# A change to a kernel

A Trainium2 kernel in raw Bass. Each change is traced through the code before it is run; then its result is given, and at the end why.

## The inputs

From the reference program:

~~~python
D_MODEL = 2048
BATCH = 1
SEQ = 256
DEPTH = 1
MEM_LEN = 256
HEAD_DIM = 64
A_WIDTH = 3 * D_MODEL // 8
A_HEADS = A_WIDTH // HEAD_DIM
A_PATTERNS = ((128, 1), (512, 4), (2048, 16))
B_WIDTH = D_MODEL // 4
B_HEADS = B_WIDTH // HEAD_DIM
BLOCK_Q = 128
C_HEADS = 4
C_VW = 3 * D_MODEL // 8
C_DV = C_VW // C_HEADS
C_DK = C_DV // 2
C_KW = C_HEADS * C_DK
C_GATE_RANK = 16
C_GATE_TAU = 16.0
C_CHUNK = 64
MIX_WIDTH = A_WIDTH + B_WIDTH + C_VW
PROJ_SPLITS = (A_WIDTH, A_WIDTH, A_WIDTH, B_WIDTH, B_WIDTH, B_WIDTH, B_HEADS, C_KW, C_KW, C_VW, C_VW, C_GATE_RANK)
PROJ_WIDTH = sum(PROJ_SPLITS)
CROSS_HEADS = 4
CROSS_DH = 128
CROSS_WIDTH = CROSS_HEADS * CROSS_DH
D_FF = ((8 * D_MODEL // 3 + 127) // 128) * 128
CONV_W = 3
REL_BUCKETS = 32
REL_MAX_DIST = 2048
EPS = 1e-6
NSA_HEADS = 8
NSA_KV_GROUPS = 2
NSA_HPG = NSA_HEADS // NSA_KV_GROUPS
NSA_HEAD_DIM = 128
NSA_WIDTH = NSA_HEADS * NSA_HEAD_DIM
NSA_KV_WIDTH = NSA_KV_GROUPS * NSA_HEAD_DIM
CMP_BLOCK = 32
def setup_inputs(seed=0):
    out = dict(first_inputs(seed))
    for name, value in second_inputs(seed + 1).items():
        if name != "x":
            out[name + "_2"] = value
    return out
def setup_inputs(seed=0):
    import zlib
    import numpy as np
    out = dict(_drawn_inputs(seed))
    spreads = {}
    factors = {'mem_norm': 6.445,
     'f_bias': 46.784,
     'c_gate_b': 3.023,
     'norm_cross': 8.0,
     'conv_b': 5.035,
     'ln1_w_2': 4.812,
     'cmp_pe_k_2': 116.183,
     'cmp_pe_v_2': 97.764,
     'gdn_norm_w_2': 22.223,
     'ln2_w_2': 13.176,
     'ln_f_w_2': 21.877,
     'norm_ffn': 3.702,
     'rel_table_2': 10.739,
     'cmp_w1_k_2': 2.686}
    for name, (base, spread) in spreads.items():
        noise = np.random.default_rng([zlib.crc32(name.encode()), seed]).standard_normal(out[name].shape)
        drawn = base * np.exp(spread * noise) if base else spread * noise
        out[name] = jnp.asarray(drawn.astype(out[name].dtype))
    for name, factor in factors.items():
        out[name] = (out[name] * factor).astype(out[name].dtype)
    return out
~~~

## The kernel

This version passes the check below. Parts that the changes do not touch are left out, as marked.

~~~python
import numpy as np
from contextlib import ExitStack
import concourse.bass as bass
from concourse import mybir
F32 = mybir.dt.float32
F32R = mybir.dt.float32r
ACT = mybir.ActivationFunctionType
ALU = mybir.AluOpType
AX = mybir.AxisListType
P = 128
S = 256
TT = S // P
D = 2048
# ... lines 14 to 17 left out
CH = 512
# ... lines 19 to 38 left out
TOE = 384
# ... lines 40 to 55 left out
def build(nc, t_in, out):
    ctx = ExitStack()
    with ctx:
        def sb(name, shape, dt=F32, c=ctx):
            return c.enter_context(nc.sbuf_tensor(name, shape, dt))
        def sem(name):
            return ctx.enter_context(nc.semaphore(name))
        pe_, act_, dve_ = nc.tensor, nc.scalar, nc.vector
# ... lines 64 to 72 left out
        st = sb("st", [P, 128])
        ones = sb("ones", [P, P])
        eps_c = sb("eps_c", [P, 1])
# ... lines 76 to 87 left out
        at_end = {k: sem(f"{k}_stage") for k in ("pe", "act", "dve")}
        landed = {}
        stages = []
        class Gemm:
            base_item = 0
            base_chunk = 0
            every = []
            unmet = False
# ... lines 96 to 131 left out
            def load(self, e):
                def body(n, first):
                    for j in range(self.ipc):
                        i = self.b + n * self.ipc + j
                        if not (first and self.b + j < RAW):
                            e.wait_ge(lo_ready, i - RAW + 1)
                        elif self.b == 0:
                            x_load(e, j)
                        e.dma_start(w_raw[:, (self.slot(n, j)) % RAW, 0:self.cols(j)],
                                    self.w[bass.ds(n * self.ipc + j, 1), :, 0:self.cols(j)].rearrange(
                                        "a p f -> p (a f)")).then_inc(raw_ready[self.slot(n, j) % RAW], 16)
                self.chunks(e, body)
# ... lines 144 to 149 left out
            def make_hi(self, e, n, j):
# ... lines 151 to 154 left out
                act_.activation(w_hi[:, s % SPL, 0:k], w_raw[:, s % RAW, 0:k], ACT.Copy).then_inc(hi_ready, 1)
# ... lines 156 to 160 left out
            def split(self, e, make, evacuate, epilogue):
                at = Gemm.every.index(self)
                k = "act" if make is Gemm.make_hi else "dve"
                def body(n, first):
                    for j in range(self.ipc):
# ... lines 166 to 171 left out
                        if first and j == 2 and self.norm:
                            if make is Gemm.make_hi:
                                self.norm.root(e, 1)
                            else:
                                self.norm.inverse(e, 1).then_inc(scaled, 1)
# ... lines 177 to 194 left out
            def out_act(self, e, n):
                if self.both_act:
                    e.wait_ge(tile0_done, self.c + n + 1)
                    self.ea(e, n, 0)
                    e.wait_ge(item_done, self.b + (n + 1) * self.ipc)
                    self.ea(e, n, 1)
                elif self.ea:
                    e.wait_ge(tile0_done, self.c + n + 1)
                    self.ea(e, n)
            def out_dve(self, e, n):
                if self.both_act:
                    return
                if not self.ea:
                    e.wait_ge(tile0_done, self.c + n + 1)
                    self.ed(e, n, 0)
                e.wait_ge(item_done, self.b + (n + 1) * self.ipc)
                self.ed(e, n, 1)
            def act(self, e):
                self.split(e, Gemm.make_hi, self.out_act, lambda e, n, part: self.epi.act(e, n, part))
            def dve(self, e):
                self.split(e, Gemm.make_lo, self.out_dve, lambda e, n, part: self.epi.dve(e, n, part))
            def pe_item(self, e, n, j, first):
                hi, lo = self.lhs
                last = self.ipc - 1
# ... lines 219 to 222 left out
                if first and self.lhs_from is not None:
                    base, kt0 = self.lhs_from
                    pairs = (sum(self.kts[:j + 1]) - kt0 + 1) // 2
                    if pairs > 0:
                        e.wait_ge(turned_lo, base + pairs)
                if first and self.hidden_from is not None:
                    base, tiles = self.hidden_from
                    e.wait_ge(ep_lo, base - (-sum(self.kts[:j + 1]) // tiles))
# ... lines 231 to 246 left out
                if j == last and len(self.tiles) == 1:
                    e.sem_inc(tile0_done, 1)
            def pe(self, e):
                def body(n, first):
                    for j in range(self.ipc):
                        self.pe_item(e, n, j, first)
                        if first and ("pe", j) in self.behind:
                            self.behind["pe", j](e)
                        if self.epi and j == 0 and not first:
                            self.epi.pe(e, n - 1)
                    if first and "pe" in self.after_first:
# ... lines 258 to 265 left out
        def rows_to(dst, width=CH, f=ACT.Copy, norm=None):
            def ea(e, n):
                if norm:
                    e.wait_ge(scaled, norm.ready)
                act_.activation(dst[:, 0, bass.ds(n * width, width)], acc[0][:, 0:width], f,
                                scale=norm.inv(0) if norm else 1.0).then_inc(evac[0], 1)
            def ed(e, n, t):
                o = dst[:, t, bass.ds(n * width, width)]
                if norm:
                    dve_.tensor_scalar(o, acc[t][:, 0:width], norm.inv(t), None, ALU.mult).then_inc(evac[t], 1)
# ... lines 276 to 278 left out
        def add_to_x():
            def ed(e, n, t):
                xs = x[:, t, bass.ds(n * CH, CH)]
                dve_.tensor_tensor(xs, acc[t][:], xs, ALU.add).then_inc(evac[t], 1)
            return None, ed
        class Steps:
            unmet = False
            def __init__(self, name, pe=None, act=None, dve=None, parts=1):
                self.name = name
                self.f = {"pe": pe, "act": act, "dve": dve}
                self.parts = parts
            def walk(self, k, e):
                if self.parts > 1 and self.f[k]:
                    yield from self.f[k](e)
                elif self.parts > 1:
                    for _ in range(self.parts):
                        yield
                elif self.f[k]:
                    self.f[k](e)
                    yield
                else:
                    yield
            def run(self, k, e):
                for _ in self.walk(k, e):
                    pass
        fenced = {k: sem(f"{k}_fence") for k in ("pe", "act", "dve")}
        fences = [0]
        class Together:
            def __init__(self, name, gemms, work, slots=None, after=None):
                self.name, self.gemms, self.work = name, gemms, work
                self.unmet = False
# ... lines 310 to 318 left out
                self.after = {i: [i - 1] for i in range(1, len(work))} if after is None else after
                self.order = sorted((q, i, p) for i, s in enumerate(slots) for p, q in enumerate(s))
                ends = [i for q, i, p in self.order if p == work[i].parts - 1]
                self.through = {i: fences[0] + n + 1 for n, i in enumerate(ends)}
                fences[0] += len(work)
            def pieces(self, k, e):
                walks = {}
                for q, i, p in self.order:
                    w = self.work[i]
                    if p == 0:
                        for other in fenced:
                            if other != k and self.after.get(i):
                                e.wait_ge(fenced[other], max(self.through[d] for d in self.after[i]))
                        walks[i] = w.walk(k, e)
                    next(walks[i])
                    if p == w.parts - 1:
                        for _ in walks[i]:
                            pass
                        e.drain().then_inc(fenced[k], 1)
                    yield
# ... lines 339 to 346 stand in the diff
                for q, (g, n, j) in enumerate(items):
                    if k == "pe":
                        g.pe_item(e, n, j, n == 0)
                    else:
# ... lines 351 to 357 stand in the diff
                        if q == 1 and g.norm and k == "dve":
                            g.norm.inverse(e, 1).then_inc(scaled, 1)
                    while done < len(slots) and slots[done] <= q:
                        next(work)
                        done += 1
                if k != "pe":
                    g, n, _ = items[-1]
                    (g.out_act if k == "act" else g.out_dve)(e, n)
                for _ in work:
                    pass
        turned = sem("turned")
        turned_hi = sem("turned_hi")
        turned_lo = sem("turned_lo")
        turns = [0]
        def to_lhs(src, n, hi, lo, kt0=0, gain=None):
            base = turns[0]
            turns[0] += n // 2
            W = len(wk)
            def pe(e):
                for p in range(n // 2):
                    if p >= W:
                        e.wait_ge(turned_lo, base + p - W + 1)
# ... lines 380 to 385 left out
            def act(e):
                for p in range(n // 2):
                    e.wait_ge(turned, base + p + 1)
                    b = wk[p % W]
                    if gain is None:
                        ins = act_.activation(hi[:, kt0 + 2 * p:kt0 + 2 * p + 2, :],
                                              b[:].rearrange("p (c s) -> p c s", c=2), ACT.Copy)
                    else:
                        for i in (2 * p, 2 * p + 1):
                            ins = act_.activation(hi[:, kt0 + i, :], b[:, (i % 2) * S:(i % 2 + 1) * S], ACT.Copy,
                                                  scale=gain[:, i:i + 1])
                    ins.then_inc(turned_hi, 1)
            def dve(e):
                for p in range(n // 2):
                    e.wait_ge(turned_hi, base + p + 1)
                    b = wk[p % W]
                    if gain is None:
                        k = slice(kt0 + 2 * p, kt0 + 2 * p + 2)
                        ins = dve_.tensor_tensor(lo[:, k, :], b[:].rearrange("p (c s) -> p c s", c=2),
                                                 hi[:, k, :].bitcast(F32), ALU.subtract)
                    else:
                        for i in (2 * p, 2 * p + 1):
                            ins = dve_.scalar_tensor_tensor(out=lo[:, kt0 + i, :], in0=b[:, (i % 2) * S:(i % 2 + 1) * S],
                                                            scalar=gain[:, i:i + 1], in1=hi[:, kt0 + i, :].bitcast(F32),
                                                            op0=ALU.mult, op1=ALU.subtract)
                    ins.then_inc(turned_lo, 1)
            return pe, act, dve
        def turn(name, src, n, hi, lo, kt0=0):
            s = Steps(name, *to_lhs(src, n, hi, lo, kt0))
            s.unmet = True
# ... lines 416 to 420 left out
        def to_tiles(pairs, scale=None):
            base = tr_groups[0]
            tr_groups[0] += len(pairs)
            banks = (wk[0], wk[1], wk[2], wk[3])
            def pe(e):
                for i, (src, dst) in enumerate(pairs):
                    if i >= 4:
                        e.wait_ge(tr_out, base + i - 3)
# ... lines 429 to 435 left out
            def act(e):
                for i, (src, dst) in enumerate(pairs):
                    e.wait_ge(tr_done, base + i + 1)
                    bank = banks[i % 4][0:dst.shape[0], 0:S]
                    if len(dst.shape) == 3:
                        bank = bank.rearrange("p (t c) -> p t c", t=TT)
                    act_.activation(dst, bank, ACT.Copy,
                                    scale=1.0 if scale is None else scale[i]).then_inc(tr_out, 1)
                    if i % 4 == 3 or i == len(pairs) - 1:
                        yield
            return pe, act, None, -(-len(pairs) // 4)
        squared = sem("squared")
        scaled = sem("scaled")
        norms = [0]
        class Norm:
            def __init__(self):
                self.base = norms[0]
                norms[0] += TT
                self.ready = self.base + TT
            def inv(self, t):
                c = 64 + self.base + t
                return st[:, c:c + 1]
            def of(self, src, row):
                self.src, self.row = src, row
            def root(self, e, t):
                act_.activation(self.row(t), self.src[:, t, :], ACT.Square, accum_out=st[:, t:t + 1])
                e.drain()
                act_.activation(st[:, 2 + t:3 + t], st[:, t:t + 1], ACT.Sqrt, scale=1.0 / D,
                                bias=eps_c[:]).then_inc(squared, 1)
            def inverse(self, e, t):
                e.wait_ge(squared, self.base + t + 1)
                return dve_.reciprocal(self.inv(t), st[:, 2 + t:3 + t])
        a_gained, a_summed, a_squares, a_scale = [sem(n) for n in (
            "along_gained", "along_summed", "along_squares", "along_second")]
        alongs = [0, 0, 0]
        class Along:
# ... lines 472 to 491 left out
            def squares(self, e, c, at=80):
                if at == 80:
                    self.added(e, c)
                else:
                    e.wait_ge(a_gained, self.gained + c + 1)
                for t in range(TT):
                    col = at + t * 4 + c
                    ins = act_.activation(self.junk[:, t * CH:(t + 1) * CH], self.block(t, c), ACT.Square,
                                          accum_out=st[:, col:col + 1])
                if self.row is not None and at == 80:
                    ins.then_inc(a_squares, 1)
                elif c == self.blocks - 1:
                    ins.then_inc(a_done, 1)
            def gain_x(self, e, c):
                e.wait_ge(a_squares, self.gained + c + 1)
                for t in range(TT):
                    ins = dve_.tensor_tensor(self.block(t, c), self.block(t, c), self.row[:, c * CH:(c + 1) * CH],
                                             ALU.mult)
                ins.then_inc(a_gained, 1)
            def turn(self, e, c):
                if self.row is None:
                    self.added(e, c)
                else:
                    e.wait_ge(a_gained, self.gained + c + 1)
                if c:
                    e.wait_ge(turned_lo, self.base + 2 * c)
# ... lines 518 to 524 left out
            def hi(self, e, c):
                for p in (2 * c, 2 * c + 1):
                    e.wait_ge(turned, self.base + p + 1)
                    for i in (2 * p, 2 * p + 1):
                        ins = act_.activation(h_hi[:, i, :], wk[4 + p % 2][:, (i % 2) * S:(i % 2 + 1) * S], ACT.Copy,
                                              scale=self.gain[:, i:i + 1])
                    ins.then_inc(turned_hi, 1)
            def lo(self, e, c):
                for p in (2 * c, 2 * c + 1):
                    e.wait_ge(turned_hi, self.base + p + 1)
# ... lines 535 to 540 left out
            def summed(self, e, at, to):
                return dve_.tensor_reduce(st[:, to:to + TT], st[:, at:at + TT * 4].rearrange("p (t c) -> p t c", t=TT),
                                          AX.X, ALU.add)
            def root(self, e):
                e.wait_ge(a_summed, self.sums + 1)
                act_.activation(st[:, 98:100], st[:, 96:98], ACT.Sqrt, scale=1.0 / D,
                                bias=eps_c[:]).then_inc(squared, TT)
                if self.row is not None:
                    e.wait_ge(a_scale, self.seconds + 1)
                    act_.activation(st[:, 102:104], st[:, 100:102], ACT.Sqrt, scale=1.0 / D,
                                    bias=eps_c[:]).then_inc(squared, TT)
            def inverse(self, e):
                e.wait_ge(a_done, self.sums + 1)
# ... lines 554 to 556 left out
                ins.then_inc(a_summed, 1)
                one = self.first or self.norm
                e.wait_ge(squared, one.base + TT)
# ... lines 560 to 562 left out
                if self.row is not None:
# ... lines 564 to 566 left out
                    e.sem_inc(a_scale, 1)
                    e.sem_inc(scaled, TT)
                    two = 64 + self.norm.base
                    e.wait_ge(squared, self.norm.base + TT)
# ... lines 571 to 574 left out
                e.sem_inc(scaled, TT)
        a_done = sem("along_squared")
        def norm_to_lhs(name, src, rows, hi, lo, gain, need=None):
            norm = Norm()
            norm.of(src, lambda t: rows[:, t, :])
            base = turns[0]
# ... lines 581 to 585 left out
            def act(e):
                if need:
                    need(e)
                ta(e)
                norm.gemm.make_hi(e, 0, 1)
                norm.root(e, 0)
            def dve(e):
                td(e)
                norm.gemm.make_lo(e, 0, 1)
                norm.inverse(e, 0).then_inc(scaled, 1)
# ... lines 596 to 609 left out
        class Unit:
            def __init__(self, q, k, v, blocks, scale, bias=None, kw=P, extra=None, gate=None, first=True,
                         last=True, part=(0, P), hi=None, lo=None):
# ... lines 613 to 617 left out
                at = 0
# ... lines 619 to 621 left out
        def attention(name, units, L, PT, need=None, needs={}):
# ... lines 623 to 686 left out
            def act(e):
                for i in range(N + 4):
                    if 2 <= i < N + 2:
                        u = units[i - 2]
                        e.wait_ge(p_turned, ub + i - 1)
                        if i >= 4:
                            e.wait_ge(o_done, ub + i - 3)
                        c = sum(len(k_) for _, k_, _ in u.seg) * P
                        act_.activation(PT[0:u.kw, i % 2, 0:c], tb[0:u.kw, 0:c], ACT.Copy).then_inc(p_copied, 1)
                    if i < N:
                        u = units[i]
                        e.wait_ge(s_max, ub + i + 1)
                        for n, (qt, kts, at) in enumerate(u.seg):
                            a = L[:, i % 2, at:at + len(kts) * u.kw]
                            ins = act_.activation(a, a, ACT.Exp, bias=st[:, 16 + 8 * (i % 2) + n:17 + 8 * (i % 2) + n],
                                                  accum_out=st[:, 18 + 8 * (i % 2) + n:19 + 8 * (i % 2) + n])
                        ins.then_inc(s_exp, 1)
                    if i >= 4 and units[i - 4].last:
                        u = units[i - 4]
                        e.wait_ge(o_done, ub + i - 3)
                        act_.activation(u.hi, ov[u.out % 2][u.part[0]:u.part[1], 0:S], ACT.Copy).then_inc(o_hi, 1)
                    yield
# ... lines 709 to 755 left out
        def stage_end(e, k, i, s):
            e.drain().then_inc(at_end[k], 1)
            for other in at_end:
                if other != k and not s.unmet:
                    e.wait_ge(at_end[other], i + 1)
        def bc(ap, n):
            return ap.unsqueeze(1).to_broadcast([ap.shape[0], n, ap.shape[1]])
        def load(e, name, dst, src, after=None):
            if name not in landed:
                landed[name] = sem("in_" + name)
            if after is not None:
                for k in at_end:
                    e.wait_ge(at_end[k], after)
            e.dma_start(dst, src).then_inc(landed[name], 16)
        def got(e, name, loads=1):
            if name not in landed:
                landed[name] = sem("in_" + name)
            e.wait_ge(landed[name], 16 * loads)
        pool_steps = []
        def at(label):
# ... lines 776 to 795 left out
        def toe_pool(e):
# ... lines 797 to 801 left out
            for rows, row in ((row1, tsum[0]), (row2, tsum[1])):
                e.dma_start(rows, row).then_inc(toe_rows, 16)
# ... lines 804 to 806 left out
            for table, rows, heads in ((toe1, row1, A_H), (toe2, row2, N_H)):
                every = bass.AP(tensor=rows.tensor, offset=0, ap=[[0, P], [1, heads * TOE]])
                e.dma_start(table, every).then_inc(toe_dma, 16)
# ... lines 810 to 822 left out
        class Mix:
            norm = Norm()
            blocks = D // CH
            base = turns[0]
            turns[0] += KD // 2
            lhs_from = (base, 0)
        def mix_turn(c):
            def f(e):
                got(e, f"x{c}")
                for p in (2 * c, 2 * c + 1):
                    if p >= len(wk):
                        e.wait_ge(turned_lo, Mix.base + p - len(wk) + 1)
# ... lines 835 to 841 left out
        def mix_hi(c):
            def f(e):
                for p in (2 * c, 2 * c + 1):
                    e.wait_ge(turned, Mix.base + p + 1)
                    for i in (2 * p, 2 * p + 1):
                        ins = act_.activation(h_hi[:, i, :], wk[p % len(wk)][:, (i % 2) * S:(i % 2 + 1) * S], ACT.Copy,
                                              scale=gains[:, 0, i:i + 1])
                    ins.then_inc(turned_hi, 1)
            return f
        def mix_lo(c):
            def f(e):
                for p in (2 * c, 2 * c + 1):
                    e.wait_ge(turned_hi, Mix.base + p + 1)
# ... lines 855 to 884 left out
        def mix_inverses(e):
            for t in range(TT):
                mix.norm.inverse(e, t).then_inc(scaled, 1)
# ... lines 888 to 953 left out
        def small1_act(e):
            got(e, "small1", 4)
            act_.activation(ws1_hi[:], w_s1, ACT.Copy).then_inc(s1_split, 1)
            e.wait_ge(s1_mm, 1)
            for t in range(TT):
                ins = act_.activation(srow[:, t * 24:(t + 1) * 24], wk[0][:, t * 24:(t + 1) * 24], ACT.Copy,
                                      scale=mix.norm.inv(t))
# ... lines 961 to 963 left out
            act_.activation(glt, wk[1][0:C_R, 0:S], ACT.Copy).then_inc(s1_gl, 1)
# ... lines 965 to 968 left out
            act_.activation(la_t, la_t, ACT.Ln, bias=ones[:, 0:1]).then_inc(s1_ln, 1)
# ... lines 970 to 1002 left out
        def toeplitz(e, name, dst, table, heads, at_stage):
            landed[name] = sem("in_" + name)
            for k, sems in (at_stage.items() if isinstance(at_stage, dict) else ((k, at_stage) for k in at_end)):
                if isinstance(at_stage, dict):
                    e.wait_ge(fenced[k], sems)
                else:
                    e.wait_ge(at_end[k], sems)
# ... lines 1010 to 1044 left out
        stages.append(Steps("split_ab", None,
                            lambda e: act_.activation(h_hi[:, 0:10, :], o_ab, ACT.Copy).then_inc(ab_hi, 1),
# ... lines 1047 to 1127 left out
        def gla_act(e):
# ... lines 1129 to 1139 left out
            act_.activation(st[:, 40:48], st[:, 32:40], ACT.Sqrt, scale=1.0 / C_DV, bias=eps_c[:]).then_inc(g_ss, 1)
# ... lines 1141 to 1199 left out
        sq = sb("sq", [P, 4, S], F32, ar)
# ... lines 1201 to 1207 left out
        def stage_rows(f, width, stg, norm):
            def ea(e, n):
                e.wait_ge(scaled, norm.ready)
                act_.activation(stg[:, 0, 0:width], acc[0][:, 0:width], f, scale=norm.inv(0)).then_inc(evac[0], 1)
# ... lines 1212 to 1219 left out
        class Hidden:
            def __init__(self, kind, n, kt0, ct0, tiles, chunk0, bufs):
                self.f_hi, self.f_lo, self.stg, self.sq = bufs
                self.kind, self.kt0, self.ct0, self.tiles, self.chunk0 = kind, kt0, ct0, tiles, chunk0
                self.base = ep_n[0]
                ep_n[0] += n
            def pe(self, e, n):
                i = self.base + n
                for t in range(TT):
                    e.wait_ge(evac[t], self.chunk0 + n + 1)
                if self.base or not isinstance(n, int) or n:
# ... lines 1231 to 1243 left out
            def act(self, e, n, part):
                i, k = self.base + n, self.tiles
                if self.kind == "conv":
                    if part == 0:
                        e.wait_ge(stg_turned, i + 1)
                        for c in range(k):
                            w = self.taps(n, c)
                            ins = act_.activation(cv[:, c, :], wk[1][:, c * S:(c + 1) * S], ACT.Identity,
                                                  scale=w[:, 2:3], bias=w[:, 3:4])
                        ins.then_inc(ep_tap, 1)
                    else:
# ... lines 1255 to 1257 left out
                        act_.activation(self.out(self.f_hi, n), self.sq[:, 0:k, :], ACT.Copy).then_inc(ep_hi, 1)
                elif part == 0:
                    e.wait_ge(stg_turned, i + 1)
                    for b in range(2):
                        act_.activation(self.sq[:, 2 * b:2 * b + 2, :], wk[b][:].rearrange("p (c s) -> p c s", c=2),
                                        ACT.Square)
                    e.drain()
                else:
                    act_.activation(self.out(self.f_hi, n), self.sq[:], ACT.Copy).then_inc(ep_hi, 1)
            def dve(self, e, n, part):
                i, k = self.base + n, self.tiles
                if self.kind == "conv":
# ... lines 1270 to 1280 left out
                    else:
                        e.wait_ge(ep_silu, i + 1)
                        dve_.tensor_tensor(self.sq[:, 0:k, :], cv[:, 0:k, :],
                                           wk[0][:, 0:k * S].rearrange("p (c s) -> p c s", c=k),
                                           ALU.mult).then_inc(ep_mul, 1)
                if part == 1:
                    e.wait_ge(ep_hi, i + 1)
                    kk = k if self.kind == "conv" else 4
                    dve_.tensor_tensor(self.out(self.f_lo, n), self.sq[:, 0:kk, :], self.out(self.f_hi, n).bitcast(F32),
                                       ALU.subtract).then_inc(ep_lo, 1)
        before_up = len(stages)
        pool_steps.append(lambda e: load(e, "cw", cw[:], t_in["conv1"], after=before_up))
        pool_steps.append(lambda e: load(e, "norm_final", row_nf[:], t_in["norm_final"].to_broadcast([P, D])))
        ffn = stages[-1]
        def up(name, kind, kt0, ct0, tiles, f, width=CH, norm=None, first=False):
            g = Gemm(name, lhs, 0, *stage_rows(f, width, stg, norm.norm))
            if first:
                g.follows(norm)
            g.needs = "cw" if first and kind == "conv" else None
            g.epi = Hidden(kind, g.n, kt0, ct0, tiles, g.c, (f_hi, f_lo, stg, sq))
            g.unmet = True
            stages.append(g)
            return g
        def down(name, hidden, tiles):
            g = Gemm(name, flhs, 0, *add_to_x())
            g.hidden_from = (hidden.epi.base, tiles)
            return g
        hidden = up("up_a", "conv", 0, 0, 2, ACT.Copy, norm=ffn, first=True)
        stages.append(down("down_a", hidden, 2))
        hidden = up("up_b", "conv", 0, 22, 2, ACT.Copy, norm=ffn)
# ... lines 1311 to 1330 stand in the diff
        sm = sb("sm", [P, 368], F32, ar2)
        gtt = sb("gtt", [8, 2, S], F32, ar2)
        arg = ExitStack()
        pg = sb("pg", [P, TT, 3072], F32, arg)
        arn = ExitStack()
        p2 = sb("p2", [P, TT, P2_N], F32, arn)
        tt2 = sb("tt2", [P, 16, S], F32, arn)
        lp2 = sb("lp2", [P, 4 * TOE], F32, arn)
        misc = sb("misc", [P, 1024], F32, arn)
        l2 = lp2[:, 0:2 * TOE].rearrange("p (a b) -> p a b", a=2)
        pt2 = lp2[:, 2 * TOE:].rearrange("p (a b) -> p a b", a=2)
        tt2f = tt2[:].rearrange("p a b -> p (a b)")
        final = Along(down_b, gains[:, 4, :], sq[:].rearrange("p a b -> p (a b)"), row_nf)
        ln1 = final
        x_out = sem("x_spilled")
        x_dram = nc.dram_tensor("x_scratch", (P, TT, D), F32, kind="Internal").ap()
        gate_dram = nc.dram_tensor("gate_scratch", (P, TT, 2 * D), F32, kind="Internal").ap()
        rescaled = sem("x_normed")
        def spill_x(e):
# ... lines 1350 to 1353 left out
        spilled = Steps("spill_x", None, x_gone, x_gone)
        win2 = Gemm("win2", lhs, 0, *rows_to(p2, norm=ln1.norm))
        win2.lhs_from = final.lhs_from
        def along_final():
            jobs = []
            for c in range(final.blocks):
# ... lines 1360 to 1367 left out
            def act(e):
                for q, c, part in jobs:
                    if part == 0:
                        final.squares(e, c)
                    elif part == 1:
                        final.squares(e, c, 88)
                    elif part == 2:
                        final.hi(e, c)
                    else:
                        final.root(e)
                    yield
            def dve(e):
                got(e, "norm_final")
                for q, c, part in jobs:
                    if part == 0:
                        final.gain_x(e, c)
                    elif part == 2:
                        final.lo(e, c)
                    elif part == 3:
                        final.inverse(e)
                    yield
            return Steps("along_final", pe, act, dve, len(jobs)), [q for q, c, part in jobs]
        def rescale_dve(e):
            for t in range(TT):
                dve_.tensor_scalar(x[:, t, :], x[:, t, :], final.first.inv(t), None, ALU.mult).then_inc(rescaled, 1)
# ... lines 1393 to 1401 left out
        def small2_pool(e):
            e.wait_ge(turned_lo, final.base + KD // 2)
            load(e, "small2", w_s2, t_in["w_small2"])
            load(e, "small2", pe_t, t_in["pe_t"])
            load(e, "small2", alog, t_in["a_log"].to_broadcast([P, 8]))
            load(e, "small2", dtb, t_in["dt_bias"].to_broadcast([P, 8]))
        pool_steps.append(small2_pool)
# ... lines 1409 to 1445 left out
        def small2_act(e):
            got(e, "small2", 4)
            act_.activation(ws2_hi, w_s2, ACT.Copy).then_inc(s2_split, 1)
            for _ in range(1 + QUARTERS):
                yield
        def small2b_act(e):
            e.wait_ge(s2_cols, 1)
            act_.activation(cols2, wk[4][0:40, 0:S], ACT.Copy).then_inc(s2_colc, 1)
# ... lines 1454 to 1467 left out
            act_.activation(ya, ya, ACT.Ln, bias=ones[:, 0:1]).then_inc(s2_ln, 1)
# ... lines 1469 to 1535 left out
        def flat_dve(e):
# ... lines 1537 to 1539 left out
            for k in range(2):
# ... lines 1541 to 1556 left out
                e.sem_inc(f_hi_s, 1)
            dve_.tensor_copy(flat_lo[:, 2 * FW:2048], lp2[:, 1100:1100 + 2048 - 2 * FW])
            yield
        def flat_act(e):
            for k in range(2):
                e.wait_ge(f_sum, k + 1)
                act_.activation(flat_hi[:, k * FW:(k + 1) * FW], lp2[:, 0:FW], ACT.Copy).then_inc(f_hi_s, 1)
# ... lines 1564 to 1583 left out
        for k, name in enumerate(("cmp_k", "cmp_v")):
            def ed(e, n, t, k=k):
                if t == 0:
                    e.sem_inc(evac[0], 1)
# ... lines 1588 to 1593 left out
        def cmp_act(e):
# ... lines 1595 to 1597 left out
            act_.activation(h_t.rearrange("p k a c -> p (k a c)"), wk[0][:, 0:120], ACT.Copy).then_inc(c_ht, 1)
# ... lines 1599 to 1674 left out
        def conv_act(e):
            got(e, "cw2")
            for i in range(26):
                if i < 24:
                    e.wait_ge(v_tr, i + 1)
                    act_.activation(tg[:, i, :], wk[i % 4][:, 0:S], ACT.Copy, scale=cw2[:, i, 3:4]).then_inc(v_first, 1)
# ... lines 1681 to 1712 left out
        def unit_act(e):
# ... lines 1714 to 1716 left out
            act_.activation(ssn, ssn, ACT.Sqrt, bias=eps_c[:]).then_inc(n_rt, 1)
# ... lines 1718 to 1772 left out
        def delta(b):
# ... lines 1774 to 1825 left out
            def act(e):
                for t in range(TT):
                    for o in range(2):
                        e.wait_ge(d_m, z4 + 2 * t + o + 1)
                        a = AT[t] if o == 0 else LT[t]
                        act_.activation(a, a, ACT.Exp).then_inc(d_x, 1)
                yield
                yield
                for t in range(TT):
                    e.wait_ge(d_lt, z2 + t + 1)
                    act_.activation(LT[t], bank4[2 * t], ACT.Copy).then_inc(d_ltc, 1)
                yield
                for l in range(NL):
                    for t in range(TT):
                        e.wait_ge(d_M, zl + 2 * l + t + 1)
                        act_.activation(MM[t], bank4[t], ACT.Copy).then_inc(d_Mc, 1)
                    yield
                    yield
# ... lines 1844 to 1885 left out
        def state(b):
# ... lines 1887 to 1919 left out
            def act(e):
                e.wait_ge(y_u0, b + 1)
                act_.activation(V0, bank4[0], ACT.Copy).then_inc(y_u0c, 1)
                yield
                e.wait_ge(y_s1, b + 1)
                act_.activation(S1, bank4[2], ACT.Copy).then_inc(y_s1c, 1)
                yield
                e.wait_ge(y_v1, b + 1)
                act_.activation(V1, bank4[4], ACT.Copy).then_inc(y_v1c, 1)
                yield
                e.wait_ge(y_o, 2 * b + 1)
                act_.activation(heads_of(pg, 0, 2048 + 512 * b, 4), bank4[3], ACT.Copy)
                act_.activation(heads_of(pg, 1, 2048 + 512 * b, 4), bank4[0], ACT.Copy).then_inc(y_o, 1)
                yield
            def dve(e):
                e.wait_ge(y_w, b + 1)
                dve_.tensor_scalar(WT, bank4[1], -1.0, None, ALU.mult).then_inc(y_wc, 1)
                yield
                yield
                yield
                e.wait_ge(y_o, 2 * b + 2)
                for j, h in hs:
                    o = pg[:, 1, 2048 + h * P:2048 + (h + 1) * P]
                    dve_.scalar_tensor_tensor(out=o, in0=bank4[5][:, j, :], scalar=expg[:, 8 + h:9 + h], in1=o,
                                              op0=ALU.mult, op1=ALU.add)
                yield
# ... lines 1946 to 1949 left out
        def gate_ea(e, n, t):
            if n >= 2 and t == 0:
                e.wait_ge(gates_out[n % 2], 16 * (n // 2))
            act_.activation(x[:, t, 1024 + (n % 2) * CH:1024 + (n % 2 + 1) * CH], acc[t][:],
                            ACT.Sigmoid, scale=ln1.norm.inv(t)).then_inc(evac[t], 1)
        merge = Gemm("merge", lhs, 0, gate_ea, None)
        merge.both_act = True
        stages.append(Together("gdn+merge", [merge], gdn))
        def gates_pool(e):
            for n in range(merge.n):
                for t in range(TT):
                    e.wait_ge(evac[t], merge.c + n + 1)
                e.dma_start(gate_dram[:, :, n * CH:(n + 1) * CH],
                            x[:, :, 1024 + (n % 2) * CH:1024 + (n % 2 + 1) * CH]).then_inc(gates_out[n % 2], 16)
        pool_steps.append(gates_pool)
        argt.close()
        ob_hi = sb("ob_hi", [P, 8, S], F32R, arg)
        ob_lo = sb("ob_lo", [P, 8, S], F32R, arg)
        gm = sb("gm", [P, TT, 2 * D], F32, arg)
        gn_bc = tri[:, 0, 0:P]
        after_gdn = len(stages)
        def gates_back(e):
            load(e, "gn", gn_bc, t_in["gdn_norm"].to_broadcast([P, P]), after=after_gdn)
            for n in range(merge.n):
                e.wait_ge(gates_out[n % 2], 16 * (n // 2 + 1))
                cols = slice(n * CH, (n + 1) * CH)
                load(e, f"gates{n}", gm[:, :, cols], gate_dram[:, :, cols])
        pool_steps.append(gates_back)
        o_sq, o_rt = sem("delta_squared"), sem("delta_root")
        sso, rto = sm[:, 336:352], sm[:, 352:368]
        def gnorm_act(e):
# ... lines 1981 to 1984 left out
            act_.activation(sso, sso, ACT.Sqrt, scale=1.0 / G_D, bias=eps_c[:]).then_inc(o_rt, 1)
        def gnorm_dve(e):
            got(e, "gn")
# ... lines 1988 to 1992 left out
            dve_.reciprocal(rto, sso)
# ... lines 1994 to 2004 left out
        gnorm = Steps("gnorm", None, gnorm_act, gnorm_dve)
        turn_ob = Steps("turn_ob", *to_lhs(lambda t, i: pg[:, t, 2048 + i * P:2048 + (i + 1) * P], 8, ob_hi, ob_lo))
        def pa_ed(e, n, t):
            if t == 0:
                got(e, f"gates{n}")
            g = gm[:, t, n * CH:(n + 1) * CH]
            dve_.tensor_tensor(g, acc[t][:], g, ALU.mult).then_inc(evac[t], 1)
        def pb_ed(e, n, t):
            if t == 0:
                got(e, f"gates{4 + n}")
            g, a = gm[:, t, D + n * CH:D + (n + 1) * CH], gm[:, t, n * CH:(n + 1) * CH]
# ... lines 2016 to 2018 left out
        stages.append(Together("pa+gnorm", [Gemm("pa", (oa_hi, oa_lo), 0, None, pa_ed)], [gnorm, turn_ob]))
        after_pa = len(stages)
        pool_steps.append(lambda e: load(e, "x_back2", x[:], x_dram, after=after_pa))
        stages.append(Gemm("pb", (ob_hi, ob_lo), 0, None, pb_ed))
        turn_m = turn("turn_m", lambda t, i: gm[:, t, i * P:(i + 1) * P], KD, h_hi, h_lo)
        stages.append(turn_m)
        stages.append(Steps("x_back2", None, None, lambda e: got(e, "x_back2")))
        stages[-1].unmet = True
        stages.append(Gemm("wo", lhs, 0, *add_to_x()))
        stages[-1].lhs_from = turn_m.lhs_from
        stages.append(norm_to_lhs("norm_ln2", x, gm[:, 0, :].rearrange("p (t c) -> p t c", t=TT), h_hi, h_lo, gains[:, 5, :]))
        ln2 = stages[-1]
        arg.close()
        ar2.close()
        before_f2 = len(stages)
        arf = ExitStack()
        f_hi = sb("f2_hi", [P, 32, S], F32R, arf)
        f_lo = sb("f2_lo", [P, 32, S], F32R, arf)
# ... lines 2037 to 2053 stand in the diff
        @block.sync
        def _(e):
            load(e, "ident", ident[:], t_in["ident"])
# ... lines 2057 to 2070 stand in the diff
                stage_end(e, k, i, s)
        @block.tensor
        def _(e):
            program(e, "pe")
        @block.scalar
        def _(e):
            program(e, "act")
        @block.vector
        def _(e):
            program(e, "dve")
def layout(i):
    f = np.float32
    a = {}
    def cols(w, order):
        return np.concatenate([w[:, s:s + n] for s, n in order], axis=1)
    def weights(name, w):
        _, n, kts, width = {s[0]: s for s in gemm_specs()}[name]
        K = sum(kts)
        assert w.shape == (K * P, n * width), (name, w.shape)
# ... lines 2090 to 2103 left out
    first = cols(w, [(qa, 768), (ka, 768), (qb, 512), (kb, 512), (va, 768), (vb, 512), (qc, 384), (kc, 384),
                     (vc, 768), (rc, 768)])
    weights("win", first[:, 0:8 * CH])
    weights("winc", first[:, 8 * CH:])
# ... lines 2108 to 2187 left out
def kernel(**inputs):
# ... lines 2189 to 2192 left out
    t_in = {k: nc.dram_tensor("in_" + k, v.shape, F32, kind="ExternalInput").ap() for k, v in arrays.items()}
# ... lines 2194 to 2197 left out
~~~

## The check

Each version is built for the chip and then run in the instruction-level simulator with its race detector on. The run must end, and the outputs must be finite and agree with the reference within bounds. A version can fail by a data race, a semaphore race, a deadlock, NaN or inf, wrong values, a read of memory that it has not written, or a refusal by the build. The simulator fills memory that was never written with NaN and refuses most reads of bytes that still belong to an earlier tile.

## Change 1, to the kernel above

~~~diff
--- before.py
+++ after.py
@@ -339,8 +339,7 @@
             def run(self, k, e):
                 items = [(g, n, j) for g in self.gemms for n in range(g.n) for j in range(g.ipc)]
                 at = Gemm.every.index(self.gemms[-1])
-                nxt = Gemm.every[at + 1]
-                ahead = items + [(nxt, 0, 0)]
+                ahead = items + [(g, 0, 0) for g in Gemm.every[at + 1:at + 2]]
                 make = Gemm.make_hi if k == "act" else Gemm.make_lo
                 work, done = self.pieces(k, e), 0
                 slots = [q for q, i, p in self.order]
@@ -351,7 +350,7 @@
                         if j == 0 and q:
                             (g0, n0, _) = items[q - 1]
                             (g0.out_act if k == "act" else g0.out_dve)(e, n0)
-                        if q or not g.norm:
+                        if (q or not g.norm) and q + 1 < len(ahead):
                             make(ahead[q + 1][0], e, ahead[q + 1][1], ahead[q + 1][2])
                         if q == 1 and g.norm and k == "act":
                             g.norm.root(e, 1)
@@ -1311,20 +1310,6 @@
         up("up_t", "conv", 20, 42, 1, ACT.Copy, CH // 2, norm=ffn)
         down_b = down("down_b", hidden, 2)
         ar.close()
-        def norm_times(name, row, gain_bc):
-            norm = Norm()
-            norm.of(x, lambda t: row)
-            def act(e):
-                for t in range(TT):
-                    norm.root(e, t)
-            def dve(e):
-                got(e, name)
-                for t in range(TT):
-                    norm.inverse(e, t)
-                    e.drain()
-                    dve_.scalar_tensor_tensor(out=x[:, t, :], in0=x[:, t, :], scalar=norm.inv(t), in1=gain_bc,
-                                              op0=ALU.mult, op1=ALU.mult).then_inc(scaled, 1)
-            return Steps(name, None, act, dve)
         ar2 = ExitStack()
         oa_hi = sb("oa_hi", [P, 8, S], F32R, ar2)
         oa_lo = sb("oa_lo", [P, 8, S], F32R, ar2)
@@ -2037,17 +2022,51 @@
         stg = sb("stg2", [P, TT, CH], F32, arf)
         sq = sb("sq2", [P, 4, S], F32, arf)
         flhs = (f_hi, f_lo)
+        row_out = sb("row_out", [P, D], F32, arf)
+        pool_steps.append(lambda e: load(e, "norm_out", row_out[:], t_in["ln_f"].to_broadcast([P, D]),
+                                         after=before_f2 + 1))
         for half_ in ("a", "b"):
             hidden = up("up2_" + half_, "square", 0, 0, 4, ACT.Relu, norm=ln2, first=half_ == "a")
-            stages.append(down("down2_" + half_, hidden, 4))
-        fin = ExitStack()
-        row_f = sb("row_f", [P, D], F32, fin)
-        gain_f = sb("gain_f", [P, D], F32, fin)
-        pool_steps.append(lambda e: load(e, "norm_out", gain_f[:], t_in["ln_f"].to_broadcast([P, D]),
-                                         after=before_f2))
-        stages.append(norm_times("norm_out", row_f[:], gain_f[:]))
-        OUT = x[:]
-        fin.close()
+            down2 = down("down2_" + half_, hidden, 4)
+            if half_ == "a":
+                stages.append(down2)
+        last = Along(down2, None, sq[:].rearrange("p a b -> p (a b)"), row_out, turns_=False)
+        y_done = [sem("out_left"), sem("out_right")]
+        LEFT = D - CH
+        def out_act(e):
+            for c in range(last.blocks - 1):
+                last.squares(e, c)
+                yield
+            act_.activation(st[:, 110:111], eps_c[:], ACT.Sqrt)
+            yield
+        def out_dve(e):
+            got(e, "norm_out")
+            for c in range(last.blocks - 1):
+                last.gain_x(e, c)
+                yield
+            yield
+        stages.append(Together("down2_b+out", [down2], [Steps("out_blocks", None, out_act, out_dve, last.blocks)],
+                               [8, 16, 24, 30]))
+        stages[-1].unmet = True
+        def end_act(e):
+            last.squares(e, last.blocks - 1)
+            e.wait_ge(a_summed, last.sums + 1)
+            act_.activation(st[:, 98:100], st[:, 96:98], ACT.Sqrt, scale=1.0 / D, bias=eps_c[:]).then_inc(squared, TT)
+            e.wait_ge(scaled, last.first.ready)
+            act_.activation(x[:, 1, 0:LEFT], x[:, 1, 0:LEFT], ACT.Copy, scale=last.first.inv(1)).then_inc(y_done[0], 1)
+        def end_dve(e):
+            e.wait_ge(a_squares, last.gained + last.blocks)
+            last.summed(e, 80, 96).then_inc(a_summed, 1)
+            e.wait_ge(squared, last.first.base + TT)
+            c = 64 + last.first.base
+            dve_.reciprocal(st[:, c:c + TT], st[:, 98:100])
+            e.drain()
+            e.sem_inc(scaled, TT)
+            dve_.tensor_scalar(x[:, 0, 0:LEFT], x[:, 0, 0:LEFT], last.first.inv(0), None, ALU.mult).then_inc(y_done[0], 1)
+            for t in range(TT):
+                dve_.scalar_tensor_tensor(out=x[:, t, LEFT:D], in0=x[:, t, LEFT:D], scalar=last.first.inv(t),
+                                          in1=row_out[:, LEFT:D], op0=ALU.mult, op1=ALU.mult).then_inc(y_done[1], 1)
+        stages.append(Steps("norm_out", None, end_act, end_dve))
         arf.close()
         out_done = sem("out_done")
         block = ctx.enter_context(nc.Block())
@@ -2057,14 +2076,15 @@
             load(e, "gains", gains[:], t_in["gains"])
             for g in Gemm.every:
                 g.load(e)
+            e.wait_ge(y_done[0], TT)
+            e.dma_start(out[:, :, 0:LEFT], x[:, :, 0:LEFT]).then_inc(out_done, 16)
+            e.wait_ge(y_done[1], TT)
+            e.dma_start(out[:, :, LEFT:D], x[:, :, LEFT:D]).then_inc(out_done, 16)
+            e.wait_ge(out_done, 32)
         @block.gpsimd
         def _(e):
             for f in pool_steps:
                 f(e)
-            for k in at_end:
-                e.wait_ge(at_end[k], len(stages))
-            e.dma_start(out, OUT).then_inc(out_done, 16)
-            e.wait_ge(out_done, 16)
         def program(e, k):
             for i, s in enumerate(stages):
                 s.run(k, e)
~~~

### Trace

1. The diff, hunk by hunk.
- `Together.run`: `ahead` becomes `items + [(g, 0, 0) for g in Gemm.every[at + 1:at + 2]]`, and `make` gains the guard `q + 1 < len(ahead)`.
- `norm_times` is deleted.
- The second FFN gains `row_out` ([P, 2048] F32, 8 KiB per partition, in `arf`), loaded under "norm_out" with `after=before_f2 + 1`. `fin`, `row_f` and `gain_f` go.
- `down2_b` moves into a `Together` with `out_blocks` (4 parts, slots 8, 16, 24, 30). `last = Along(...)` uses `sq2` as junk and `st` columns 80 to 87 and 96 to 99.
- A new final stage runs `end_act` and `end_dve`, on `a_squares`, `a_summed`, `squared`, `scaled`, `y_done[0]` and `y_done[1]`.
- The output moves from gpsimd to sync as two DMAs. The three `at_end` waits go with the old one.

2. The guard. `down2_b` is the last Gemm created, so the slice is empty and `len(ahead) == len(items)`. With 4 chunks of 8 items, which the slots suggest (the specs are left out), there are 32. At q=0 item 1 is made if the Gemm has no norm; `down` sets none in the printed lines. At q=14 item 15 is made, at q=30 item 31, and at q=31 the guard skips. Item 0 is the preceding `up2_b`'s work, as before. For an earlier Together the slice has one element, the same list as the old `nxt`. No make is lost.

3. Piece counts. `out_act` yields three times in its loop and once after the dummy Sqrt: 4. `out_dve` yields 3 + 1 = 4. PE has no function and yields `parts` = 4 times. All three agree with `last.blocks` = 4. The normalising of a flat slot list lies in omitted lines 310 to 318, and `turns_` in omitted lines 472 to 491. Neither can be checked, and no fault is inferred from them.

4. Can the pieces deadlock? At q=8 DVE runs `out_dve` for chunk 0, which needs `item_done` for items 0 to 7. Their splits were made by q=6. DVE then makes item 9 and enters `gain_x(0)`, waiting `a_squares >= gained + 1`. ACT at q=8 makes item 9 and runs `squares(0)`, which waits on chunk 0's evacuation, already issued by DVE before its wait. Chunk 1 at q=16 and chunk 2 at q=24 repeat this. After q=31, `out_dve` evacuates chunk 3, and only then does `end_act` need it. If the chunks had fewer items, the final `for _ in work` would still finish the pieces, in the same dependency order per block. No cycle.

5. Is x squared before it is gained? `squares` reads `block(t, c)` for t=0 and 1, and the t=1 instruction increments `a_squares`. `gain_x` waits for it. The Trainium skill says ScalarE's queue is strict FIFO, so the t=0 read precedes that completion. DVE therefore multiplies blocks 0 to 2 after the squares. Block 3 is squared in `end_act` and gained in `end_dve` by `in1=row_out[:, LEFT:D]`. LEFT = 2048 - 512 = 1536, exactly blocks 0 to 2. Each column is gained once.

6. The junk buffer. `sq2` holds 4 x 256 = 1024 floats, and the two junk slices of 512 fill it. Could DVE still read `sq2` for `up2_b`'s last epilogue? That read is `dve_.tensor_tensor(self.out(self.f_lo, n), self.sq[...]...)` with `.then_inc(ep_lo, 1)`. PE waits on `ep_lo` through `hidden_from` before consuming the last hidden tiles, and chunk 0 of `down2_b` contracts all of them. `squares(0)` follows that chunk's evacuation. The suspicion closes on `e.wait_ge(ep_lo, ...)`.

7. `row_out` reuses old space. `norm_to_lhs("norm_ln2", ..., gm...)` leaves root(1) to the first Gemm after it: `if first and j == 2 and self.norm: ... self.norm.root(e, 1)`. That writes the old `gm` bytes during stage index `before_f2`. Could the gain's DMA overlap it? The load waits for all `at_end` at `before_f2 + 1`, which are incremented by drains after `up2_a`. The extra 1 covers precisely that late write. DVE executes `got(e, "norm_out")` before its first `gain_x`, and `end_dve` is later on the same engine. The gpsimd wait depends only on `up2_a`, so it closes no cycle.

8. Space in `arf`: f2_hi 32768, f2_lo 32768, stg2 4096, sq2 4096, row_out 8192, or 81920 bytes. The old form peaked at 73728 + 16384 = 90112 with `fin` open. The peak shrinks.

9. Counters. `squared` and `scaled` are cumulative. `Along.inverse` waits for `one = self.first or self.norm` and afterwards for `self.norm.base + TT`, consistent with `first` allocated before `norm`. `last.first` thus takes the base the old `norm_out` norm had. `squared` gets TT from the one Sqrt, and `scaled` gets TT from `e.sem_inc(scaled, TT)`. Nothing waits for `last.norm`, whose increments never come. With `row` set and `at == 80`, only `a_squares` moves, four times, meeting `last.gained + last.blocks`. `a_done` is neither incremented nor awaited here.

10. Does the inverse column hit the accumulators at 80? Column 64 + base needs base <= 14. The allocations plainly visible are Mix, two for `final`, and ln2, plus the ffn norm. Others are in omitted code. No printed line shows a base of 16.

11. The final statistics.
- DVE waits for `a_squares`, and `summed` reduces 80:88 as (2, 4) into 96:98, then increments `a_summed`.
- ACT waits for it, writes 98:100 and increments `squared`.
- DVE waits, takes the reciprocal, executes `e.drain()`, then increments `scaled`.

The skill warns that a [P,1] scalar read straight after its DVE writer is stale. Here the explicit drain separates the reciprocal from `tensor_scalar`, and ACT reads `inv(1)` only after `scaled`. Earlier gains of x by DVE were drained at the last piece too. ACT writes x[:, 1, 0:1536], DVE writes x[:, 0, 0:1536] and x[:, :, 1536:2048]: disjoint.

12. `unmet = True` on the Together removes the stage barrier before `end_act`. Its first access is `last.squares(e, 3)`, whose `added` is omitted but serves the same purpose for `final`. The extra Sqrt into `st[:, 110:111]` reads `eps_c`, a written constant. No printed line uses column 110. All operands are SBUF F32, legal on both engines.

13. Output. `y_done[0]` has two increments, one ACT and one DVE, and the wait is for 2, so no subset satisfies it. `y_done[1]` gets two from DVE for a wait of 2. These cover all final writes of each region. Two DMAs add 32 to `out_done`, and the only wait is the full 32, so the skill's warning on shared DMA counts does not bite. The sync engine has issued every weight load before waiting, so PE is not starved. Two semaphores are new. The total cannot be formed.

14. Removed names: `norm_times`, `OUT`, `row_f` and `gain_f` have no printed remaining use.

15. Weighing. No fault follows from a printed line. The riskiest new access is the DMA into `row_out` over bytes that the deferred ln2 root writes, closed by `after=before_f2 + 1`. Next is the in-place gain of x, closed by `e.wait_ge(a_squares, ...)`. What remains is in the omitted `Along` and slot handling. The forecast is that the version passes.

Verdict before the run: it passes the check (chance of passing: 84 in 100).

### Result

The version passed the check. It also gave the right result on a Trainium2 chip.

## Why change 1 passed

A near version failed with a data race:

~~~text
RaceCondition: Single-core race (core 0)
WRITE(row_out) without proper synchronization with prior op WRITE(gm) which is Activation instruction #1064, but this WRITE is only synchronized with Activation instructions through #1062. The current op is SDMA packets on SWDGE queue 0 (qPoolDynamic) engines 0,1,2,3,4,5,6,7,8,9,10,11,12,13,14,15 (#89 on engine 0).
Prior Instruction I-13368 : ACT Activation out=[dt.float32@gm_set+2048:[[8192, 128], [1, 2048]], dt.float32@st_set+1:[[128, 128], [1, 1]]] in=[dt.float32@x_set+2048:[[4096, 128], [1, 2048]], 0, 1, 0] func=ActivationFunctionType.Square 
[cut]
~~~

From that version to this one:

~~~diff
--- before.py
+++ after.py
@@ -1311,18 +1311,4 @@
         down_b = down("down_b", hidden, 2)
         ar.close()
-        def norm_times(name, row, gain_bc):
-            norm = Norm()
-            norm.of(x, lambda t: row)
-            def act(e):
-                for t in range(TT):
-                    norm.root(e, t)
-            def dve(e):
-                got(e, name)
-                for t in range(TT):
-                    norm.inverse(e, t)
-                    e.drain()
-                    dve_.scalar_tensor_tensor(out=x[:, t, :], in0=x[:, t, :], scalar=norm.inv(t), in1=gain_bc,
-                                              op0=ALU.mult, op1=ALU.mult).then_inc(scaled, 1)
-            return Steps(name, None, act, dve)
         ar2 = ExitStack()
         oa_hi = sb("oa_hi", [P, 8, S], F32R, ar2)
@@ -2039,5 +2025,5 @@
         row_out = sb("row_out", [P, D], F32, arf)
         pool_steps.append(lambda e: load(e, "norm_out", row_out[:], t_in["ln_f"].to_broadcast([P, D]),
-                                         after=before_f2))
+                                         after=before_f2 + 1))
         for half_ in ("a", "b"):
             hidden = up("up2_" + half_, "square", 0, 0, 4, ACT.Relu, norm=ln2, first=half_ == "a")
~~~

`row_out` is allocated in `arf`, after `arg.close()` has freed `gm`. The message shows that its bytes overlap `gm`'s. One write into `gm` comes late. `norm_ln2` runs only `norm.root(e, 0)`, and the next Gemm, `up2_a`, runs `self.norm.root(e, 1)` at `if first and j == 2 and self.norm`. That Square writes its unneeded elementwise result through `self.row(t)` into the second 2048 columns of `gm[:, 0, :]`.

`up2_a` is stage index `before_f2`. Its `stage_end` drains and brings `at_end` to `before_f2 + 1`. The printed `after=before_f2 + 1` therefore holds the gain's DMA behind the Square.

The near version waited only for `before_f2`, the end of `norm_ln2`. Its message names both sides: the prior op is an Activation Square with out `gm_set+2048`, accumulator `st_set+1` and in `x_set+2048`, which is `root(e, 1)`. The later op is the DMA `WRITE(row_out)` on the Pool queue, synchronized only through Activation #1062 while the Square is #1064. Without the wait, the Square could land on the loaded gain.

The deciding rule, that two writes of the same bytes must be ordered, comes from the message. The stage arithmetic comes from the code. The removal of `norm_times` is inert.

The trace in hindsight. The forecast was right. Step 7 decided it: it named the deferred root, its target in the old `gm` bytes and the extra 1, which is the pair that the near message prints. Recounted: 32768 + 32768 + 4096 + 4096 + 8192 = 81920, against 90112 before; four increments of `a_squares`; two each on `y_done[0]` and `y_done[1]`; 32 on `out_done`.

Steps 3, 10 and 12 leaned on left-out lines: the slot handling, the norm bases and `added`. Step 2 took 32 items from the slots. The pass settles that none of these breaks the check, and the chip run gave the right result, but neither gives the actual bases or item count.

To carry over. When a prefetch is aimed at a buffer that reuses freed bytes, find the last accesses to the old tensor, reads and writes, including junk outputs that a deferred step issues inside the next stage, and make the DMA wait for something that proves them complete, as here the end of that stage.
